# A change to a kernel

A Trainium2 kernel in Tile for eight cores. Each change is traced through the code before it is run; then its result is given, and at the end why.

## The inputs

From the reference program:

~~~python
D_MODEL = 1024
BATCH = 1
SEQ = 1024
DEPTH = 2
CHUNK = 64
N_META = 16
N_MIXERS = 2
EPS = 1e-6
GLA_HEADS = 4
GLA_KEY = D_MODEL // 2
GLA_DK = GLA_KEY // GLA_HEADS
GLA_DV = D_MODEL // GLA_HEADS
GLA_GATE_RANK = 16
GLA_TAU = 16.0
GLA_IN = 2 * GLA_KEY + 2 * D_MODEL
ATT_HEADS = 8
ATT_HEAD_DIM = D_MODEL // ATT_HEADS
KV_LATENT = 256
IDX_HEADS = 8
IDX_DIM = 64
TOPK_MAX = 256
Q_BLOCK = 128
DSA_IN = ATT_HEADS * ATT_HEAD_DIM + KV_LATENT + IDX_HEADS * IDX_DIM + IDX_DIM + IDX_HEADS
REL_BUCKETS = 32
REL_MAX_DIST = 128
D_FF = -(-(8 * D_MODEL) // (3 * 256)) * 256
N_GLA = (DEPTH + 1) // 2
N_DSA = DEPTH // 2
kernel_name = "hybrid_gla_dsa_streaming_trunk"
_drawn_inputs = setup_float32
def setup_float32(seed: int = 0) -> dict:
    key = jax.random.key(0)
    ks = jax.random.split(key, 20)
    nrm = lambda k, shape, fan_in: jax.random.normal(k, shape, jnp.float32) * fan_in ** -0.5
    gain = lambda k, shape: 1.0 + 0.05 * jax.random.normal(k, shape, jnp.float32)
    return {
        "x": jax.random.normal(ks[0], (BATCH, SEQ, D_MODEL), jnp.float32),
        "meta": jax.random.normal(ks[1], (N_META, D_MODEL), jnp.float32),
        "norm_mix": gain(ks[2], (DEPTH, D_MODEL)),
        "norm_ffn": gain(ks[3], (DEPTH, D_MODEL)),
        "norm_final": gain(ks[4], (D_MODEL,)),
        "gla_w_in": nrm(ks[5], (N_GLA, D_MODEL, GLA_IN), D_MODEL),
        "gla_w_a1": nrm(ks[6], (N_GLA, D_MODEL, GLA_GATE_RANK), D_MODEL),
        "gla_w_a2": nrm(ks[7], (N_GLA, GLA_GATE_RANK, GLA_KEY), GLA_GATE_RANK),
        "gla_b_a": 0.1 * jax.random.normal(ks[8], (N_GLA, GLA_KEY), jnp.float32),
        "gla_g_out": gain(ks[9], (N_GLA, D_MODEL)),
        "gla_w_out": nrm(ks[10], (N_GLA, D_MODEL, D_MODEL), D_MODEL),
        "dsa_w_in": nrm(ks[11], (N_DSA, D_MODEL, DSA_IN), D_MODEL),
        "dsa_g_kv": gain(ks[12], (N_DSA, KV_LATENT)),
        "dsa_w_uk": nrm(ks[13], (N_DSA, ATT_HEADS, KV_LATENT, ATT_HEAD_DIM), KV_LATENT),
        "dsa_w_uv": nrm(ks[14], (N_DSA, ATT_HEADS, KV_LATENT, ATT_HEAD_DIM), KV_LATENT),
        "dsa_w_out": nrm(ks[15], (N_DSA, ATT_HEADS * ATT_HEAD_DIM, D_MODEL), ATT_HEADS * ATT_HEAD_DIM),
        "rel_bias": 0.5 * jax.random.normal(ks[16], (REL_BUCKETS, ATT_HEADS), jnp.float32),
        "ffn_w_in": nrm(ks[17], (DEPTH, D_MODEL, 2 * D_FF), D_MODEL),
        "ffn_w_out": nrm(ks[18], (DEPTH, D_FF, D_MODEL), D_FF),
    }
def setup_float32(seed=0):
    import zlib
    import numpy as np
    out = dict(_drawn_inputs(seed))
    spreads = {}
    factors = {'dsa_g_kv': 6.639}
    for name, (base, spread) in spreads.items():
        noise = np.random.default_rng([zlib.crc32(name.encode()), seed]).standard_normal(out[name].shape)
        drawn = base * np.exp(spread * noise) if base else spread * noise
        out[name] = __import__('jax').numpy.asarray(drawn.astype(out[name].dtype))
    for name, factor in factors.items():
        out[name] = (out[name] * factor).astype(out[name].dtype)
    return out
def setup_inputs():
    return {k: jnp.asarray(v).astype(jnp.bfloat16) for k, v in setup_float32(0).items()}
~~~

## The kernel

This version passes the check below. Parts that the changes do not touch are left out, as marked.

~~~python
import ml_dtypes
import numpy as np
import concourse.bass as bass
import concourse.tile as tile
from concourse import mybir
F32 = mybir.dt.float32
F32R = mybir.dt.float32r
BF = mybir.dt.bfloat16
F16 = mybir.dt.float16
AF = mybir.ActivationFunctionType
ALU = mybir.AluOpType
AX = mybir.AxisListType
D = 1024
FF = 2816
EPS = 1e-6
NR = 12
BIG = 1.0e30
# ... lines 18 to 36 left out
def _constants():
# ... lines 38 to 44 left out
    per = np.zeros((8, 128, 4), np.float32)
# ... lines 46 to 50 left out
    kc = np.concatenate([1 + np.arange(1024) // 64, np.zeros(16)]).astype(np.float32)[None]
    rel = np.arange(2080) - 1039
    oh = (_rel_bucket(rel)[None, :] == np.arange(32)[:, None]).astype(ml_dtypes.bfloat16)
    return pack, per, kc, oh
def kernel(tc, ins, outs):
    nc = tc.nc
    V, S, G, T, Y = nc.vector, nc.scalar, nc.gpsimd, nc.tensor, nc.sync
    pack, per, kcv, oh = _constants()
# ... lines 59 to 66 left out
    gpid = G.partition_id()
    x, meta = ins["x"], ins["meta"]
    out = outs[0]
    import contextlib
    with contextlib.ExitStack() as top:
        cst = top.enter_context(tc.sbuf_pool(name="cst", bufs=1))
        ffp = top.enter_context(tc.sbuf_pool(name="ffp", bufs=4))
        wk = top.enter_context(tc.sbuf_pool(name="wk", bufs=1))
        dram = top.enter_context(tc.tile_pool(name="dram", bufs=1, space=bass.MemoryType.DRAM))
        def ctile(shape, dt, name):
            return cst.tile(shape, dt, name=name)
# ... lines 78 to 80 left out
        def refine(pool, y, m, shape, tg):
            t = pool.tile(shape, F32, name="nt" + tg)
            V.tensor_tensor(t[:], y, y, ALU.mult)
            V.scalar_tensor_tensor(t[:], t[:], -0.5, m, ALU.mult, ALU.mult)
            V.scalar_tensor_tensor(y, t[:], 1.5, y, ALU.add, ALU.mult)
        cp = ctile([128, 386], F32, "cp")
        ident, umat, jmat, ind = cp[:, 0:128], cp[:, 128:256], cp[:, 256:384], cp[:, 384:386]
        percore = ctile([128, 4], F32, "percore")
        qch, is_a, is_b = percore[:, 0:1], percore[:, 1:2], percore[:, 2:3]
        identb = ctile([128, 128], BF, "identb")
        identh = ctile([128, 128], F16, "identh")
        jb = ctile([128, 128], BF, "jb")
        onesf = ctile([128, 128], F32, "onesf")
        onesr = ctile([128, 128], F32R, "onesr")
# ... lines 95 to 100 stand in the diff
            pa2 = st.enter_context(tc.sbuf_pool(name="pa2", bufs=2))
            ps = st.enter_context(tc.psum_pool(name="psA", bufs=1))
            xr = pa.tile([128, 4, D], BF, name="xr")
            mr = pa.tile([16, D], BF, name="mr")
            for t in range(4):
                Y.dma_start(out=xr[:, t, :], in_=x[0, bass.ds(half * 512 + t * 128, 128), :])
            S.dma_start(out=cp[:], in_=pack_d[:, :])
            S.dma_start(out=mr[:], in_=meta[:, :])
            gv = pa.tile([34, 128], BF, name="gv")
# ... lines 110 to 114 left out
            for b in range(2):
                sl = slice(4 * b, 4 * b + 4)
                Y.dma_start(out=wkv[:, sl, 0:128], in_=w3[:, sl, bass.ds(hd * 128 + 512, 128)])
                Y.dma_start(out=wkv[:, sl, 128:384], in_=w3[:, sl, bass.ds(hd * 256 + 1024, 256)])
# ... lines 119 to 123 left out
            G.dma_start(out=wa2[0:16, :], in_=ins["gla_w_a2"][0])
            G.dma_start(out=wa2[16:17, :], in_=ins["gla_b_a"][:, :])
# ... lines 126 to 131 left out
            Y.dma_start(out=gob[:], in_=ins["gla_g_out"][0:1, :].to_broadcast([128, 256]))
            xo = pa.tile([128, D], BF, name="xo")
            mo = pa.tile([2, D], BF, name="mo")
# ... lines 135 to 137 left out
            wgo = cst.tile([128, 8, D], BF, name="wgo", tag="wo")
            Y.dma_start(out=wgo[:], in_=ins["gla_w_out"][0].rearrange("(k p) c -> p k c", p=128))
            V.tensor_copy(identb[:], ident)
            V.tensor_copy(identh[:], ident)
            V.tensor_copy(jb[:], jmat)
            st.enter_context(tc.manual_schedule(engines={mybir.EngineType.PE, mybir.EngineType.Activation}))
            gps = ps.tile([128, 34], BF, name="gps", tag="m", bufs=2)
            T.transpose(gps[:], gv[:], identb[0:34, 0:34])
            V.tensor_copy(gT[:, 0:34], gps[:])
            hh = pa.tile([128, 8, 528], BF, name="hh")
            hl = pa.tile([128, 8, 528], BF, name="hl")
            kvp = [ps.tile([128, 400], F32, name=f"kvp{t}", tag=f"kv{t}") for t in range(4)]
            def kv_mm(ko):
                for src in (hh, hl):
                    for t in range(4):
                        T.matmul(
                            kvp[t][:],
                            src[:, ko, t * 128 : (t + 1) * 128],
                            wkv[:, ko, :],
                            start=ko == 0 and src is hh,
                            stop=ko == 7 and src is hl,
# ... lines 159 to 161 left out
            def square(t):
                n, src = (128, xr[:, t, :]) if t < 4 else (16, mr[:])
                junk = pa2.tile([128, D], F32, name="junk", tag="junk")
                S.activation(junk[0:n, :], src, AF.Square, accum_out=ss[0:n, t : t + 1])
            for ko in range(8):
                tp = ps.tile([128, 528], BF, name="tp", tag="a", bufs=2)
                for t in range(4):
                    T.transpose(tp[:, t * 128 : (t + 1) * 128], xr[:, t, ko * 128 : (ko + 1) * 128], identb[:])
                T.transpose(tp[:, 512:528], mr[:, ko * 128 : (ko + 1) * 128], identb[0:16, 0:16])
                S.activation(hh[:, ko, :], tp[:], AF.Copy, scale=gT[:, ko : ko + 1])
                V.scalar_tensor_tensor(hl[:, ko, :], tp[:], gT[:, ko : ko + 1], hh[:, ko, :], ALU.mult, ALU.subtract)
# ... lines 173 to 182 left out
            V.tensor_scalar(ms[:], ss[:], 1.0 / D, EPS, ALU.mult, ALU.add)
            S.activation(rs[:], ms[:], AF.Ln)
            S.activation(rs[:], rs[:], AF.Exp, scale=-0.5)
            refine(pa, rs[:], ms[:], [128, 5], "a")
            V.tensor_tensor(rs2[:], rs[:], rs[:], ALU.mult)
            V.tensor_scalar(rs2n[:], rs2[:], 1.0 / 256.0, None, ALU.mult)
            def q_mm(qp, kos, c0, c1):
                for ko in kos:
                    for src in (hh, hl):
                        T.matmul(
                            qp,
                            wq[:, ko, :],
                            src[:, ko, c0:c1],
                            start=ko == 0 and src is hh,
                            stop=ko == 7 and src is hl,
                        )
            qp = ps.tile([128, 512], F32, name="qp", tag="m", bufs=2)
            q_mm(qp[:], range(2), 0, 512)
# ... lines 201 to 299 left out
            nm = pa.tile([16, 128], F32, name="nm")
# ... lines 301 to 331 left out
            def head_square(o, t, n):
                S.activation(ojk[0:n, :], o, AF.Square, accum_out=oss[0:n, t : t + 1])
            def head_scale(t0, t1, n):
                m, y, q = om[0:n, t0:t1], oy[0:n, t0:t1], ot[0:n, t0:t1]
                for t in range(t0, t1):
                    V.tensor_scalar(
                        om[0:n, t : t + 1], oss[0:n, t : t + 1], rs2n[0:n, t : t + 1], EPS, ALU.mult, ALU.add
                    )
                S.activation(y, m, AF.Ln)
                S.activation(y, y, AF.Exp, scale=-0.5)
# ... lines 342 to 344 left out
                V.scalar_tensor_tensor(y, q, 1.5, y, ALU.add, ALU.mult)
            def head_gate(o, t, n):
                f = pa2.tile([128, 256], F32, name="ogf", tag="ogf", bufs=3)
                g2 = pa2.tile([128, 2, 256], F16, name="ogh", tag="ogh", bufs=3)
                V.scalar_tensor_tensor(f[0:n, :], o, oy[0:n, t : t + 1], srg[0:n, t, :], ALU.mult, ALU.mult)
                S.copy(g2[0:n, 0, :], f[0:n, :])
                V.tensor_tensor(g2[0:n, 1, :], f[0:n, :], g2[0:n, 0, :], ALU.subtract)
                return g2
            def flip(t, n, g2):
                tpc = ps.tile([128, 4, 128], F16, name="tpc", tag="m", bufs=2)
                for a in range(2):
                    for e in range(2):
                        T.transpose(tpc[:, a * 2 + e, 0:n], g2[0:n, a, e * 128 : (e + 1) * 128], identh[0:n, 0:n])
                s0, s1, w0, w = (2 * t, 2 * t + 2, 0, 64) if n == 128 else (0, 8, 64, 2)
                V.tensor_copy(
                    comb[:, s0:s1, :, :, w0 : w0 + w].rearrange("p s a e w -> p (a e) s w"),
                    tpc[:, :, 0:n].rearrange("p q (s w) -> p q s w", w=w),
# ... lines 362 to 367 left out
            V.scalar_tensor_tensor(cb[:], mine[:, 256:257], is_b, is_a, ALU.mult, ALU.add)
            V.tensor_scalar(sin[:], smeta[:], cb[:], None, ALU.mult)
            V.scalar_tensor_tensor(sin[:], mine[:, 0:256], is_b, sin[:], ALU.mult, ALU.add)
            op = [ps.tile([128, 256], F32, name=f"op{t}", tag=f"kv{t}") for t in range(4)]
            V.tensor_copy(loc[:, 7, :], sfin[:, 0:256])
            for c in range(8):
                V.scalar_tensor_tensor(loc[:, c, :], sin[:], cum[:, c : c + 1], loc[:, c, :], ALU.mult, ALU.add)
# ... lines 375 to 380 left out
            for k2 in range(4):
                tp = ps.tile([128, 2, 132], BF, name="tpo", tag="m", bufs=2)
                for k in range(2):
                    ko = 2 * k2 + k
                    T.transpose(tp[:, k, 0:128], xo[:, ko * 128 : (ko + 1) * 128], identb[:])
                    T.transpose(tp[:, k, 128:130], mo[:, ko * 128 : (ko + 1) * 128], identb[0:2, 0:2])
                S.copy(hT[:, 2 * k2 : 2 * k2 + 2, :, 0:64], tp[:, :, 0:128].rearrange("p k (a b) -> p k a b", a=2))
                for a in range(2):
                    S.copy(hT[:, 2 * k2 : 2 * k2 + 2, a, 64:66], tp[:, :, 128:130])
# ... lines 390 to 397 left out
            ogr = wk.tile([128, 8, 264], F16, name="ogr")
            with tc.collective(replica_groups=GROUPS, shared_outs=[ogr[:]], sems=1) as cc:
                inc = cc.remote_dma_broadcast_einops(
                    ogr[:],
# ... lines 402 to 405 left out
                cc.wait_inc(cc.sems[0], inc, acquire=[ogr[:]])
        hT2 = hT[:].rearrange("p k a b -> p k (a b)")
        pw1 = top.enter_context(tc.sbuf_pool(name="pw1", bufs=1))
        pw2 = tc.alloc_tile_pool(name="pw2", bufs=1, side="right")
        wd = pw2.tile([128, 8, 1864], BF, name="wd")
        src = ins["dsa_w_in"][0].rearrange("(k p) c -> p k c", p=128)
# ... lines 412 to 417 left out
        kc = pw1.tile([128, 1040], F32, name="kc")
        bias = pw1.tile([128, 8, 1040], BF, name="bias")
        ukT = pw1.tile([128, 8, 2, 128], BF, name="ukT")
        tabd = dram.tile([8, 2080], BF, name="tabd")
        def load_dsa():
            for r in range(2):
                Y.dma_start(out=wkd[:, :, r * 64 : r * 64 + 64], in_=src[:, :, 1792:1856])
            Y.dma_start(out=wd[:, :, 1280:1864], in_=src[:, :, 1280:1864])
            Y.dma_start(out=wd[:, :, 0:1280], in_=src[:, :, 0:1280])
# ... lines 427 to 484 stand in the diff
            w = ffp.tile([128, 8, 2, 256], BF, name="fw", tag="fw")
            src = ins["ffn_w_in"][i].rearrange("(k p) c -> p k c", p=128)
            Y.dma_start(out=w[:, :, 0, :], in_=src[:, :, j * 256 : (j + 1) * 256])
            Y.dma_start(out=w[:, :, 1, :], in_=src[:, :, FF + j * 256 : FF + (j + 1) * 256])
            w2 = ffp.tile([128, 2, D], BF, name="fw2", tag="fw2")
            Y.dma_start(
                out=w2[:], in_=ins["ffn_w_out"][i, j * 256 : (j + 1) * 256, :].rearrange("(a p) c -> p a c", p=128)
            )
            return w, w2
        fl = []
        for j in range(11):
            fl.append(ffn_load(0, j))
            if j == 4:
                load_dsa()
        G.dma_start(out=ohs[:], in_=oh_d[:, :])
        G.dma_start(out=rb[:], in_=ins["rel_bias"][:, :])
        with tc.sbuf_pool(name="pc", bufs=1) as pc, tc.sbuf_pool(name="pc2", bufs=3) as pc2, tc.psum_pool(
            name="psC", bufs=1
# ... lines 503 to 517 stand in the diff
                                w2[:, a, m * 128 : (m + 1) * 128],
                                src[:, a, :],
                                start=b not in started,
                                stop=j == 10 and a == 1 and src is lo,
                                skip_group_check=True,
                            )
                            started.add(b)
            for c in range(5):
                tb = ps.tile([8, 416], F32, name="tb", tag="sp", padded_shape=[8, 512])
                T.matmul(tb[:], rb[:], ohs[:, c * 416 : (c + 1) * 416], start=True, stop=True)
                V.tensor_copy(tabs[:, c * 416 : (c + 1) * 416], tb[:])
            G.dma_start(out=tabd[:], in_=tabs[:])
            for blk in range(2):
                off = (960 - 512 * blk) - gpid * 64
                for c0, w, d in ((0, 1024, 16), (1024, 16, 0)):
# ... lines 533 to 536 left out
                    G.dma_start(out=bias[blk * 64 : blk * 64 + 64, :, c0 : c0 + w], in_=srcb)
            for h in range(8):
                for e in range(2):
                    tp = ps.tile([128, 128], BF, name="tpu", tag="sp")
                    T.transpose(tp[:], uk[:, h, e, :], identb[:])
                    V.tensor_copy(ukT[:, h, e, :], tp[:])
            pend = []
            for j in range(11):
                w = fl[j][0]
                gu = [ps.tile([128, 2, 132], F32, name=f"gu{s}", tag=f"gu{s}", bufs=2) for s in range(2)]
                for s in range(2):
                    for a in range(2):
                        for i, src in enumerate((hh, hl)):
                            for ko in range(8):
                                T.matmul(
                                    gu[s][:, a, :],
                                    w[:, ko, s, a * 128 : (a + 1) * 128],
                                    src[:, ko, :],
                                    start=ko == 0 and i == 0,
                                    stop=ko == 7 and i == 1,
                                )
# ... lines 558 to 564 stand in the diff
                pend.append((j, ahi, alo))
                if len(pend) > 1:
# ... lines 567 to 601 stand in the diff
                    inc = cc.remote_dma_broadcast_einops(
# ... lines 603 to 609 stand in the diff
                            cpz[:, e, :],
                            wd[:, ko, 1024 + e * 128 : 1152 + e * 128],
                            hh[:, ko, :],
                            start=ko == 0,
                            stop=ko == 7,
# ... lines 615 to 627 stand in the diff
                        cs[:, e, :], cpz[:, e, :], gT[:, 32 + e : 33 + e], cy[:], ALU.mult, ALU.mult
                    )
                with tc.collective(replica_groups=GROUPS, shared_outs=[call[:]], sems=1) as cc:
                    inc = cc.remote_dma_broadcast_einops(
# ... lines 632 to 652 stand in the diff
                        for i, s in enumerate((hh, hl)):
                            T.matmul(
                                wp[b * 64 : b * 64 + 64, :],
                                s[:, ko, b * 66 : b * 66 + 64],
                                wd[:, ko, 1856:1864],
                                start=ko == 0 and i == 0,
# ... lines 659 to 690 stand in the diff
                    for ko in range(8):
                        T.matmul(
                            qp[:], wd[:, ko, h * 128 : (h + 1) * 128], hv[0][:, ko], start=ko == 0, stop=ko == 7
                        )
                    S.copy(qs[:, h, :], qp[:].rearrange("p a b -> p (a b)"))
                for h in range(8):
                    qp = ps.tile([128, 2, 128], F32, name="qpl", tag="pj", bufs=2)
                    for e in range(2):
                        T.matmul(qp[:, e, :], ukT[:, h, e, :], qs[:, h, :], start=True, stop=True)
                    S.activation(qlat[:, :, h, :], qp[:], AF.Copy, scale=128.0**-0.5)
# ... lines 701 to 742 stand in the diff
                V.tensor_tensor(eq[:], eq[:], m8[:], ALU.add)
                thr = pd.tile([128, 1], F32, name="thr")
                V.tensor_reduce(thr[:], eq[:], AX.X, ALU.max)
                V.tensor_tensor(thr[:], thr[:], lob[:], ALU.max)
                V.tensor_scalar(negm[:], sc[:], thr[:], -BIG, ALU.is_lt, ALU.mult)
# ... lines 748 to 754 stand in the diff
                                qlat[:, e, h, :],
                                cv5[:, :, e, w0 : w0 + ww],
                                start=e == 0,
                                stop=False,
                            )
# ... lines 760 to 818 stand in the diff
            pg = st.enter_context(tc.sbuf_pool(name="pg", bufs=1))
            pg2 = st.enter_context(tc.sbuf_pool(name="pg2", bufs=3))
            ps = st.enter_context(tc.psum_pool(name="psG", bufs=1))
            gnf = pg.tile([128, D], BF, name="gnf")
            Y.dma_start(out=gnf[:], in_=ins["norm_final"][:].unsqueeze(0).to_broadcast([128, D]))
            for b in range(2):
                ap = ps.tile([128, 4, 128], F32, name="apF", tag="gu0", bufs=2)
                for mm in range(4):
                    m = 4 * b + mm
                    for kk in range(8):
                        T.matmul(
                            ap[:, mm, :],
                            wdo[:, kk, m * 128 : (m + 1) * 128],
                            oT[:, kk, :],
                            start=kk == 0,
                            stop=kk == 7,
                        )
                V.tensor_tensor(
# ... lines 837 to 839 left out
                    ALU.add,
                )
            hh = pg.tile([128, 8, 128], F16, name="hhg")
            norm_T(pg, ps, "sp", h3, 24, 128, False, hh, None, "g")
            act_set("silu_and_others")
            hrow = pg.tile([128, D], F32, name="hrow")
            for b in range(2):
                tr = ps.tile([128, 512], F32, name="tr", tag="sp")
# ... lines 848 to 850 left out
            acc = ps.tile([128, 2, 512], F32, name="accG")
            def down2(j, act):
                w2 = fl2[j][1]
                for a in range(2):
                    for n in range(2):
                        T.matmul(
                            acc[:, n, :],
# ... lines 858 to 863 left out
            for j in range(11):
                w = fl2[j][0]
                gu = [ps.tile([128, 2, 128], F32, name=f"gv{s}", tag=f"gu{s}", bufs=2) for s in range(2)]
                for s in range(2):
                    for a in range(2):
                        for ko in range(8):
                            T.matmul(
                                gu[s][:, a, :],
                                w[:, ko, s, a * 128 : (a + 1) * 128],
                                hh[:, ko, :],
# ... lines 874 to 880 left out
                pend.append((j, act))
# ... lines 882 to 885 left out
            V.tensor_tensor(hrow[:], hrow[:], acc[:].rearrange("p a b -> p (a b)"), ALU.add)
            fsq = pg.tile([128, D], F32, name="fsq")
            fs = pg.tile([128, 1], F32, name="fs")
            S.activation(fsq[:], hrow[:], AF.Square, accum_out=fs[:])
            fy = pg.tile([128, 1], F32, name="fy")
            V.tensor_scalar(fy[:], fs[:], 1.0 / D, EPS, ALU.mult, ALU.add)
            S.activation(fy[:], fy[:], AF.Ln)
            S.activation(fy[:], fy[:], AF.Exp, scale=-0.5)
            ob = pg.tile([128, D], BF, name="ob")
            V.scalar_tensor_tensor(ob[:], hrow[:], fy[:], gnf[:], ALU.mult, ALU.mult)
            oall = pg.tile([128, 8, D], BF, name="oall")
# ... lines 897 to 904 left out
~~~

## The check

Each version is built for the chip and then run in the instruction-level simulator with its race detector on. The run must end, and the outputs must be finite and agree with the reference within bounds. A version can fail by a data race, a semaphore race, a deadlock, NaN or inf, wrong values, a read of memory that it has not written, or a refusal by the build. The simulator fills memory that was never written with NaN and refuses most reads of bytes that still belong to an earlier tile. Tile gives a tile its slot at its first write; tiles of one tag take their slots in the order in which the code first writes them, while other ready work may be reordered; a deadlock over slots is found when the kernel is built.

## Change 1, to the kernel above

~~~diff
--- before.py
+++ after.py
@@ -95,6 +95,14 @@
         V.memset(onesf[:], 1.0)
         V.tensor_copy(onesr[:], onesf[:])
         gT = ctile([128, 36], F32, "gT")
+        mhalf = ctile([128, 132], F32, "mhalf")
+        V.memset(mhalf[:], -0.5)
+        halves = ctile([128, NR + 1], F32, "halves")
+        for i in range(NR + 1):
+            G.memset(halves[:, i : i + 1], 0.5 ** (i + 1))
+        io8 = ctile([128, 8], F32, "io8")
+        for i in range(8):
+            G.memset(io8[:, i : i + 1], 255.0 - i)
         hT = wk.tile([128, 8, 2, 66], F32, name="hT")
         with contextlib.ExitStack() as st:
             pa = st.enter_context(tc.sbuf_pool(name="pa", bufs=1))
@@ -427,58 +435,53 @@
             Y.dma_start(out=uk[:], in_=ins["dsa_w_uk"][0].rearrange("h (e p) d -> p h e d", p=128))
             Y.dma_start(out=uv[:], in_=ins["dsa_w_uv"][0].rearrange("h (e p) d -> p h e d", p=128))
             Y.dma_start(out=kc[:], in_=kc_d[0:1, :].to_broadcast([128, 1040]))
-        with tc.psum_pool(name="psB", bufs=1) as ps:
-            acc = ps.tile([128, 3, 512], F32, name="accB")
-            rv = ogr[:].rearrange("p r (a e w) -> p r a e w", a=2, e=2)
-            for m in range(8):
-                o = acc[:, m // 3, (m % 3) * 132 : (m % 3) * 132 + 132]
-                for kk in range(8):
-                    for a in range(2):
-                        T.matmul(
-                            o,
-                            wgo[:, kk, m * 128 : (m + 1) * 128],
-                            rv[:, 2 * (kk // 2) : 2 * (kk // 2) + 2, a, kk % 2, :],
-                            start=kk == 0 and a == 0,
-                            stop=kk == 7 and a == 1,
-                        )
-            for b in range(3):
-                n = 3 if b < 2 else 2
-                V.tensor_tensor(
-                    hT2[:, 3 * b : 3 * b + n, :],
-                    hT2[:, 3 * b : 3 * b + n, :],
-                    acc[:, b, 0 : n * 132].rearrange("p (a w) -> p a w", a=n),
-                    ALU.add,
-                )
-        def norm_T(pool, ps, ps_tag, src, gcol, ntok, precise, hi_out, lo_out, tg):
+        def acc_banks(ps, nm):
+            t = [ps.tile([128, 512], F32, name=f"{nm}{b}", tag=f"acc{b}") for b in range(3)]
+            return t, [
+                t[b][:, 0 : n * 132].rearrange("p (a w) -> p a w", a=n) for b, n in enumerate((3, 3, 2))
+            ]
+        psbc = top.enter_context(tc.psum_pool(name="psBC", bufs=1))
+        accBt, accB = acc_banks(psbc, "accB")
+        rv = ogr[:].rearrange("p r (a e w) -> p r a e w", a=2, e=2)
+        for m in range(8):
+            o = accBt[m // 3][:, (m % 3) * 132 : (m % 3) * 132 + 132]
+            for kk in range(8):
+                for a in range(2):
+                    T.matmul(
+                        o,
+                        wgo[:, kk, m * 128 : (m + 1) * 128],
+                        rv[:, 2 * (kk // 2) : 2 * (kk // 2) + 2, a, kk % 2, :],
+                        start=kk == 0 and a == 0,
+                        stop=kk == 7 and a == 1,
+                    )
+        def norm_T(pool, ps, ps_tag, src, gcol, ntok, precise, hi_out, lo_out, tg, add=None):
             big = dict(tag="rl", bufs=2) if tg == "d" else {}
             sq = pool.tile([128, 8, ntok], F32R, name="sq" + tg, **big)
             hg = pool.tile([128, 8, ntok], F32, name="hg" + tg, **big)
-            S.activation(sq[:, 0:4, :], src[:, 0:4, :], AF.Square)
-            V.tensor_tensor(sq[:, 4:8, :], src[:, 4:8, :], src[:, 4:8, :], ALU.mult)
-            for k2 in range(4):
+            sp = ps.tile([128, ntok], F32, name="sp" + tg, tag=ps_tag, bufs=2 if ps_tag == "pj" else 1)
+            for b, (k0, k1) in enumerate(((0, 3), (3, 6), (6, 8))):
+                n = k1 - k0
+                if add is not None:
+                    V.tensor_tensor(src[:, k0:k1, :], src[:, k0:k1, :], add[b], ALU.add)
+                S.activation(sq[:, k0:k1, :], src[:, k0:k1, :], AF.Square)
                 G.tensor_tensor(
-                    hg[:, 2 * k2 : 2 * k2 + 2, :],
-                    src[:, 2 * k2 : 2 * k2 + 2, :],
-                    gT[:, gcol + 2 * k2 : gcol + 2 * k2 + 2].unsqueeze(2).to_broadcast([128, 2, ntok]),
+                    hg[:, k0:k1, :],
+                    src[:, k0:k1, :],
+                    gT[:, gcol + k0 : gcol + k1].unsqueeze(2).to_broadcast([128, n, ntok]),
                     ALU.mult,
                 )
-            sp = ps.tile([128, ntok], F32, name="sp" + tg, tag=ps_tag, bufs=2 if ps_tag == "pj" else 1)
-            for k in range(8):
-                T.matmul(sp[:], onesr[:], sq[:, k, :], start=k == 0, stop=k == 7)
+                for k in range(k0, k1):
+                    T.matmul(sp[:], onesr[:], sq[:, k, :], start=k == 0, stop=k == 7)
             y = pool.tile([128, ntok], F32, name="y" + tg)
-            m = pool.tile([128, ntok], F32, name="m" + tg)
-            V.tensor_scalar(m[:], sp[:], 1.0 / D, EPS, ALU.mult, ALU.add)
-            S.activation(y[:], m[:], AF.Ln)
-            S.activation(y[:], y[:], AF.Exp, scale=-0.5)
-            if precise:
-                refine(pool, y[:], m[:], [128, ntok], tg)
+            V.tensor_scalar(y[:], sp[:], 1.0 / D, EPS, ALU.mult, ALU.add)
+            G.tensor_tensor(y[:], y[:], mhalf[:, 0:ntok], ALU.pow)
             yb = y[:].unsqueeze(1).to_broadcast([128, 2, ntok])
             for k2 in range(4):
                 sl = slice(2 * k2, 2 * k2 + 2)
                 if precise:
                     V.tensor_tensor(hg[:, sl, :], hg[:, sl, :], yb, ALU.mult)
                     S.copy(hi_out[:, sl, :], hg[:, sl, :])
-                    V.tensor_tensor(lo_out[:, sl, :], hg[:, sl, :], hi_out[:, sl, :], ALU.subtract)
+                    G.tensor_tensor(lo_out[:, sl, :], hg[:, sl, :], hi_out[:, sl, :], ALU.subtract)
                 else:
                     V.tensor_tensor(hi_out[:, sl, :], hg[:, sl, :], yb, ALU.mult)
         def ffn_load(i, j):
@@ -503,15 +506,15 @@
         ) as ps:
             hh = pc.tile([128, 8, 132], F16, name="hhc")
             hl = pc.tile([128, 8, 132], BF, name="hlc")
-            norm_T(pc, ps, "sp", hT2, 16, 132, True, hh, hl, "c")
-            acc = ps.tile([128, 3, 512], F32, name="accC")
+            norm_T(pc, ps, "sp", hT2, 16, 132, True, hh, hl, "c", add=accB)
+            accCt, accC = acc_banks(psbc, "accC")
             started = set()
             def down(j, hi, lo):
                 w2 = fl[j][1]
                 for a in range(2):
                     for m in range(8):
                         b = m // 3
-                        o = acc[:, b, (m % 3) * 132 : (m % 3) * 132 + 132]
+                        o = accCt[b][:, (m % 3) * 132 : (m % 3) * 132 + 132]
                         for src in (hi, lo):
                             T.matmul(
                                 o,
@@ -558,7 +561,7 @@
                 sg = pc2.tile([128, 2, 132], F32, name="sg", tag="sg")
                 S.activation(sg[:], gu[0][:], AF.Silu)
                 V.tensor_tensor(sg[:], sg[:], gu[1][:], ALU.mult)
-                ahi = pc2.tile([128, 2, 132], BF, name="ahi", tag="ahi")
+                ahi = pc2.tile([128, 2, 132], F16, name="ahi", tag="ahi")
                 alo = pc2.tile([128, 2, 132], BF, name="alo", tag="alo")
                 S.copy(ahi[:], sg[:])
                 V.tensor_tensor(alo[:], sg[:], ahi[:], ALU.subtract)
@@ -567,35 +570,31 @@
                     down(*pend.pop(0))
             act_set(LNEXP)
             down(*pend.pop(0))
-            for b in range(3):
-                n = 3 if b < 2 else 2
-                V.tensor_tensor(
-                    hT2[:, 3 * b : 3 * b + n, :],
-                    hT2[:, 3 * b : 3 * b + n, :],
-                    acc[:, b, 0 : n * 132].rearrange("p (a w) -> p a w", a=n),
-                    ALU.add,
-                )
         oT = wk.tile([128, 8, 128], F16, name="oT")
         wdo = cst.tile([128, 8, D], BF, name="wdo", tag="wo")
         Y.dma_start(out=wdo[:], in_=ins["dsa_w_out"][0].rearrange("(k p) c -> p k c", p=128))
+        PIECES = ((0, 512, 0, 64), (512, 512, 66, 64), (1024, 16, 64, 2))
         with contextlib.ExitStack() as st:
             pd = st.enter_context(tc.sbuf_pool(name="pd", bufs=1))
             hh = pd.tile([128, 8, 132], F16, name="hhd")
             hl = pd.tile([128, 8, 132], BF, name="hld")
             hv = [t[:].rearrange("p k (a b) -> p k a b", a=2)[:, :, :, 0:64] for t in (hh, hl)]
-            kall = pd.tile([128, 8, 264], BF, name="kall")
+            kall = pd.tile([128, 8, 264], F16, name="kall")
             call = pd.tile([128, 8, 264], F16, name="call")
             qlat = pd.tile([128, 2, 8, 128], F16, name="qlat")
             crow = pd.tile([128, 9, 256], F16, name="crow")
             sc = pd.tile([128, 1040], F32, name="sc")
             negm = pd.tile([128, 1040], F32, name="negm")
-            with tc.psum_pool(name="psD", bufs=1) as ps:
-                norm_T(pd, ps, "pj", hT2, 8, 132, True, hh, hl, "d")
+            V.tensor_scalar(negm[:], kc[:], qch, -BIG, ALU.is_gt, ALU.mult)
+            with tc.psum_pool(name="psD", bufs=1) as ps, tc.manual_schedule(
+                engines={mybir.EngineType.PE, mybir.EngineType.Activation}
+            ):
+                norm_T(pd, ps, "pj", hT2, 8, 132, True, hh, hl, "d", add=accC)
                 kp = ps.tile([128, 132], F32, name="kp", tag="pj", bufs=2)
-                for ko in range(8):
-                    for i, s in enumerate((hh, hl)):
+                for i, s in enumerate((hh, hl)):
+                    for ko in range(8):
                         T.matmul(kp[:], wkd[:, ko, :], s[:, ko, :], start=ko == 0 and i == 0, stop=ko == 7 and i == 1)
-                ks = pd.tile([128, 2, 132], BF, name="ks")
+                ks = pd.tile([128, 2, 132], F16, name="ks")
                 S.copy(ks[:, 0, :], kp[:])
                 V.tensor_tensor(ks[:, 1, :], kp[:], ks[:, 0, :], ALU.subtract)
                 with tc.collective(replica_groups=GROUPS, shared_outs=[kall[:]], sems=1) as cc:
@@ -603,7 +602,26 @@
                         kall[:], ks[:].rearrange("p a w -> p (a w)"), remote_sem=cc.sems[0], repeat="R p f -> S p R f"
                     )
                     cc.wait_inc(cc.sems[0], inc, acquire=[kall[:]])
-                cpz = ps.tile([128, 2, 132], F32, name="cpz", tag="pj", bufs=2)
+                qa = pd.tile([128, 4, 128], F16, name="qa")
+                qb = pd.tile([128, 4, 128], F16, name="qb")
+                def idx_q(j):
+                    qp = ps.tile([128, 2, 64], F32, name="qpi", tag="pj", bufs=2)
+                    for i in range(2):
+                        for ko in range(8):
+                            T.matmul(
+                                qp[:],
+                                wd[:, ko, 1280 + j * 128 : 1408 + j * 128],
+                                hv[i][:, ko],
+                                start=ko == 0 and i == 0,
+                                stop=ko == 7 and i == 1,
+                            )
+                    qpf = qp[:].rearrange("p a b -> p (a b)")
+                    S.copy(qa[0:64, j, :], qpf[0:64, :])
+                    S.copy(qb[64:128, j, :], qpf[64:128, :])
+                    V.tensor_tensor(qa[64:128, j, :], qpf[0:64, :], qa[0:64, j, :], ALU.subtract)
+                    V.tensor_tensor(qb[0:64, j, :], qpf[64:128, :], qb[64:128, j, :], ALU.subtract)
+                idx_q(0)
+                cpz = ps.tile([128, 2, 132], F32, name="cpz", tag="cp")
                 for e in range(2):
                     for ko in range(8):
                         T.matmul(
@@ -615,13 +633,13 @@
                         )
                 csq = pd.tile([128, 2, 132], F32R, name="csq")
                 S.activation(csq[:], cpz[:], AF.Square)
+                idx_q(1)
                 cps = ps.tile([128, 132], F32, name="cps", tag="pj", bufs=2)
                 for e in range(2):
                     T.matmul(cps[:], onesr[:], csq[:, e, :], start=e == 0, stop=e == 1)
                 cy = pd.tile([128, 132], F32, name="cy")
                 V.tensor_scalar(cy[:], cps[:], 1.0 / 256.0, EPS, ALU.mult, ALU.add)
-                S.activation(cy[:], cy[:], AF.Ln)
-                S.activation(cy[:], cy[:], AF.Exp, scale=-0.5)
+                G.tensor_tensor(cy[:], cy[:], mhalf[:, 0:132], ALU.pow)
                 cs = pd.tile([128, 2, 132], F16, name="cs")
                 for e in range(2):
                     V.scalar_tensor_tensor(
@@ -632,21 +650,8 @@
                         call[:], cs[:].rearrange("p a w -> p (a w)"), remote_sem=cc.sems[0], repeat="R p f -> S p R f"
                     )
                     cc.wait_inc(cc.sems[0], inc, acquire=[call[:]])
-                qi = pd.tile([128, 2, 4, 128], BF, name="qi")
-                for j in range(4):
-                    qp = ps.tile([128, 2, 64], F32, name="qpi", tag="pj", bufs=2)
-                    for ko in range(8):
-                        for i in range(2):
-                            T.matmul(
-                                qp[:],
-                                wd[:, ko, 1280 + j * 128 : 1408 + j * 128],
-                                hv[i][:, ko],
-                                start=ko == 0 and i == 0,
-                                stop=ko == 7 and i == 1,
-                            )
-                    qpf = qp[:].rearrange("p a b -> p (a b)")
-                    S.copy(qi[:, 0, j, :], qpf)
-                    V.tensor_tensor(qi[:, 1, j, :], qpf, qi[:, 0, j, :], ALU.subtract)
+                idx_q(2)
+                idx_q(3)
                 wp = ps.tile([128, 8], F32, name="wp", tag="pj", bufs=2)
                 for b in range(2):
                     for ko in range(8):
@@ -659,32 +664,32 @@
                                 stop=ko == 7 and i == 1,
                             )
                 ws = pd.tile([128, 8], F32, name="ws")
-                V.tensor_scalar(ws[:], wp[:], 8.0**-0.5 * 0.125, None, ALU.mult)
+                V.tensor_scalar(ws[:], wp[:], 8.0**-0.5 * 0.125 * 2.0**-40, None, ALU.mult)
                 kv5 = kall[:].rearrange("p r (a w) -> p r a w", a=2)
-                for j in range(4):
-                    spp = [
-                        ps.tile([128, 1040], F32, name=f"spp{s}", tag="sc", bufs=2, padded_shape=[128, 1536])
-                        for s in range(2)
-                    ]
-                    for c0, n, w0, ww in ((0, 512, 0, 64), (512, 512, 66, 64), (1024, 16, 64, 2)):
-                        for i, (qa, ka) in enumerate(((0, 0), (1, 0), (0, 1))):
-                            for s in range(2):
-                                r0 = s * 64
-                                T.matmul(
-                                    spp[s][:, c0 : c0 + n],
-                                    qi[r0 : r0 + 64, qa, j, :],
-                                    kv5[r0 : r0 + 64, :, ka, w0 : w0 + ww],
-                                    start=i == 0,
-                                    stop=i == 2,
-                                )
-                    for s in range(2):
-                        h = 2 * j + s
-                        rl = pd.tile([128, 1040], F32, name="rl", tag="rl", bufs=2)
-                        S.activation(rl[:], spp[s][:], AF.Relu)
-                        if h == 0:
-                            V.tensor_scalar(sc[:], rl[:], ws[:, 0:1], None, ALU.mult)
-                        else:
-                            V.scalar_tensor_tensor(sc[:], rl[:], ws[:, h : h + 1], sc[:], ALU.mult, ALU.add)
+                for h in range(8):
+                    spp = ps.tile([128, 1040], F32, name="spp", tag="sc", bufs=2, padded_shape=[128, 1536])
+                    j, r0 = h // 2, (h % 2) * 64
+                    for c0, n, w0, ww in PIECES:
+                        T.matmul(
+                            spp[:, c0 : c0 + n],
+                            (qa, qb)[h % 2][:, j, :],
+                            kv5[:, :, 0, w0 : w0 + ww],
+                            start=True,
+                            stop=False,
+                        )
+                        T.matmul(
+                            spp[:, c0 : c0 + n],
+                            (qa, qb)[h % 2][r0 : r0 + 64, j, :],
+                            kv5[r0 : r0 + 64, :, 1, w0 : w0 + ww],
+                            start=False,
+                            stop=True,
+                        )
+                    rl = pd.tile([128, 1040], F32, name="rl", tag="rl", bufs=2)
+                    S.activation(rl[:], spp[:], AF.Relu)
+                    if h == 0:
+                        V.tensor_scalar(sc[:], rl[:], ws[:, 0:1], None, ALU.mult)
+                    else:
+                        V.scalar_tensor_tensor(sc[:], rl[:], ws[:, h : h + 1], sc[:], ALU.mult, ALU.add)
                 qs = pd.tile([128, 8, 128], F16, name="qs")
                 for h in range(8):
                     qp = ps.tile([128, 2, 64], F32, name="qpa", tag="pj", bufs=2)
@@ -701,42 +706,35 @@
                 pw2.release()
                 pl = st.enter_context(tc.sbuf_pool(name="pl", bufs=1, side="right", reuse_waits="tile"))
                 lg = pl.tile([128, 8, 1040], F32, name="lg")
-                negx = negm
-                V.tensor_scalar(negx[:], kc[:], qch, -BIG, ALU.is_gt, ALU.mult)
                 lo0 = pd.tile([128, 1], F32, name="lo0")
                 hi0 = pd.tile([128, 1], F32, name="hi0")
                 V.tensor_reduce(lo0[:], sc[:], AX.X, ALU.min)
-                V.tensor_tensor_reduce(sc[:], sc[:], negx[:], 1.0, -3.0e38, ALU.add, ALU.max, accum_out=hi0[:])
-                st2 = pd.tile([128, 2, NR + 1], F32, name="st2")
+                V.tensor_tensor_reduce(sc[:], sc[:], negm[:], 1.0, -3.0e38, ALU.add, ALU.max, accum_out=hi0[:])
+                st2 = pd.tile([128, NR + 1], F32, name="st2")
                 wid = pd.tile([128, 1], F32, name="wid")
                 V.tensor_tensor(wid[:], hi0[:], lo0[:], ALU.subtract)
-                for i in range(NR + 1):
-                    V.tensor_scalar(st2[:, 0, i : i + 1], wid[:], 0.5 ** (i + 1), None, ALU.mult)
-                V.tensor_scalar(st2[:, 1, :], st2[:, 0, :], 2.0, None, ALU.mult)
-                mid = pd.tile([128, 1], F32, name="mid")
-                V.tensor_tensor(mid[:], lo0[:], st2[:, 0, 0:1], ALU.add)
+                V.tensor_scalar(st2[:], halves[:], wid[:], None, ALU.mult)
+                mid = [pd.tile([128, 3], F32, name=f"mid{i}") for i in range(2)]
+                V.tensor_tensor(mid[0][:, 0:1], lo0[:], st2[:, 0:1], ALU.add)
                 cnt = pd.tile([128, 1], F32, name="cnt")
-                gg = pd.tile([128, 1], F32, name="gg")
                 cj = pd.tile([128, 1040], BF, name="cj")
                 for i in range(NR):
-                    V.tensor_scalar(cj[:], sc[:], mid[:], 0.0, ALU.is_ge, ALU.add, accum_out=cnt[:])
-                    V.tensor_scalar(gg[:], cnt[:], 255.5, st2[:, 1, i + 1 : i + 2], ALU.is_ge, ALU.mult)
-                    V.scalar_tensor_tensor(
-                        mid[:], gg[:], st2[:, 0, i + 1 : i + 2], mid[:], ALU.subtract, ALU.add
-                    )
+                    m, m2 = mid[i % 2], mid[(i + 1) % 2]
+                    G.tensor_tensor(m[:, 1:2], m[:, 0:1], st2[:, i + 1 : i + 2], ALU.subtract)
+                    G.tensor_tensor(m[:, 2:3], m[:, 0:1], st2[:, i + 1 : i + 2], ALU.add)
+                    V.tensor_scalar(cj[:], sc[:], m[:, 0:1], -255.5, ALU.is_ge, ALU.add, accum_out=cnt[:])
+                    V.tensor_scalar(m2[:, 0:1], cnt[:], m[:, 1:2], m[:, 2:3], ALU.max, ALU.min)
+                mid = mid[NR % 2][:, 0:1]
                 hib = pd.tile([128, 1], F32, name="hib")
                 lob = pd.tile([128, 1], F32, name="lob")
-                V.tensor_tensor(hib[:], mid[:], st2[:, 0, NR : NR + 1], ALU.add)
-                V.tensor_tensor(lob[:], mid[:], st2[:, 0, NR : NR + 1], ALU.subtract)
+                V.tensor_tensor(hib[:], mid, st2[:, NR : NR + 1], ALU.add)
+                V.tensor_tensor(lob[:], mid, st2[:, NR : NR + 1], ALU.subtract)
                 V.tensor_scalar(cj[:], sc[:], hib[:], 0.0, ALU.is_ge, ALU.add, accum_out=cnt[:])
                 tmp = pd.tile([128, 1040], F32, name="tmp", tag="rl", bufs=2)
                 V.tensor_scalar(tmp[:], sc[:], hib[:], -BIG, ALU.is_ge, ALU.mult)
                 V.tensor_tensor(tmp[:], tmp[:], sc[:], ALU.add)
                 m8 = pd.tile([128, 8], F32, name="m8")
                 V.max(m8[:], tmp[:])
-                io8 = pd.tile([128, 8], F32, name="io8")
-                for i in range(8):
-                    V.memset(io8[:, i : i + 1], 255.0 - i)
                 eq = pd.tile([128, 8], F32, name="eq")
                 V.tensor_scalar(cnt[:], cnt[:], 248.0, None, ALU.max)
                 V.tensor_scalar(eq[:], io8[:], cnt[:], -2.0 * BIG, ALU.not_equal, ALU.mult)
@@ -748,7 +746,7 @@
                 cv5 = call[:].rearrange("p r (e w) -> p r e w", e=2)
                 for h in range(8):
                     lp = ps.tile([128, 1040], F32, name="lp", tag="sc", bufs=2, padded_shape=[128, 1536])
-                    for c0, n, w0, ww in ((0, 512, 0, 64), (512, 512, 66, 64), (1024, 16, 64, 2)):
+                    for c0, n, w0, ww in PIECES:
                         for e in range(2):
                             T.matmul(
                                 lp[:, c0 : c0 + n],
@@ -760,59 +758,81 @@
                         T.matmul(lp[:, c0 : c0 + n], jb[:], bias[:, h, c0 : c0 + n], start=False, stop=True)
                     S.copy(lg[:, h, :], lp[:])
                 cn = pl.tile([128, 2, 1040], F16, name="cn")
-                for c0, n, w0, ww in ((0, 512, 0, 64), (512, 512, 66, 64), (1024, 16, 64, 2)):
+                for c0, n, w0, ww in PIECES:
                     for e in range(2):
-                        G.tensor_copy(
-                            cn[:, e, c0 : c0 + n].rearrange("p (r w) -> p r w", r=8), cv5[:, :, e, w0 : w0 + ww]
-                        )
-                for kt in range(8):
+                        S.copy(cn[:, e, c0 : c0 + n].rearrange("p (r w) -> p r w", r=8), cv5[:, :, e, w0 : w0 + ww])
+                for kt in range(9):
+                    n = 128 if kt < 8 else 16
                     tp = ps.tile([128, 256], F16, name="tpc", tag="pj", bufs=2)
                     for e in range(2):
-                        T.transpose(tp[:, e * 128 : (e + 1) * 128], cn[:, e, kt * 128 : (kt + 1) * 128], identh[:])
-                    S.copy(crow[:, kt, :], tp[:])
-                tp = ps.tile([128, 256], F16, name="tpc", tag="pj", bufs=2)
-                for e in range(2):
-                    T.transpose(tp[0:16, e * 128 : (e + 1) * 128], cn[:, e, 1024:1040], identh[:])
-                S.copy(crow[0:16, 8, :], tp[0:16, :])
-            with tc.psum_pool(name="psE", bufs=2) as ps, tc.sbuf_pool(name="pe2", bufs=2) as pe2:
-                for h in range(8):
+                        T.transpose(
+                            tp[0:n, e * 128 : (e + 1) * 128], cn[:, e, kt * 128 : kt * 128 + n], identh[:]
+                        )
+                    S.copy(crow[0:n, kt, :], tp[0:n, :])
+            with tc.psum_pool(name="psE", bufs=2) as ps, tc.sbuf_pool(name="pe2", bufs=2) as pe2, tc.manual_schedule(
+                engines={mybir.EngineType.PE}
+            ):
+                def soft(h):
                     mx = pe2.tile([128, 1], F32, name="mx", tag="mx")
                     V.tensor_tensor_reduce(
                         lg[:, h, :], lg[:, h, :], negm[:], 1.0, -3.0e38, ALU.add, ALU.max, accum_out=mx[:]
                     )
                     nmx = pe2.tile([128, 1], F32, name="nmx", tag="nmx")
                     V.tensor_scalar(nmx[:], mx[:], -1.0, None, ALU.mult)
-                    pr = pe2.tile([128, 1040], F16, name="pr", tag="pr")
+                    pr = pe2.tile([128, 1040], F16, name="pr", tag="pr", bufs=3)
                     sm = pe2.tile([128, 1], F32, name="sm", tag="sm")
                     S.activation(pr[:], lg[:, h, :], AF.Exp, bias=nmx[:, 0:1], accum_out=sm[:])
                     ri = pe2.tile([128, 1], F32, name="ri", tag="ri")
                     V.reciprocal(ri[:], sm[:])
-                    V.tensor_scalar(pr[:], pr[:], ri[:], None, ALU.mult)
-                    pt = ps.tile([128, 9, 128], F16, name="pt", tag="pt")
-                    for kt in range(8):
-                        T.transpose(pt[:, kt, :], pr[:, kt * 128 : (kt + 1) * 128], identh[:])
-                    T.transpose(pt[0:16, 8, :], pr[:, 1024:1040], identh[:])
-                    ptS = pe2.tile([128, 9, 128], F16, name="ptS", tag="ptS")
-                    V.tensor_copy(ptS[:, 0:4, :], pt[:, 0:4, :])
-                    S.copy(ptS[:, 4:8, :], pt[:, 4:8, :])
-                    V.tensor_copy(ptS[0:16, 8, :], pt[0:16, 8, :])
-                    up = ps.tile([128, 2, 128], F32, name="up", tag="up")
+                    dg = pe2.tile([128, 128], F16, name="dgr", tag="dgr", bufs=3)
+                    V.tensor_scalar(dg[:], identh[:], ri[:], None, ALU.mult)
+                    return pr, dg
+                def turn(h, pr, dg):
+                    pts = pe2.tile([128, 9, 128], F16, name="ptS", tag="ptS")
+                    for b in range(3):
+                        kts = range(4 * b, min(4 * b + 4, 9))
+                        pt = ps.tile([128, 4, 128], F32, name="pt", tag="pt", bufs=4)
+                        n = 128 if b < 2 else 16
+                        for kt in kts:
+                            T.matmul(
+                                pt[0:n, kt - 4 * b, :], pr[:, kt * 128 : kt * 128 + n], dg[:], start=True, stop=True
+                            )
+                        (V.tensor_copy if b == 0 else S.copy)(
+                            pts[0:n, 4 * b : 4 * b + len(kts), :], pt[0:n, 0 : len(kts), :]
+                        )
+                    return pts
+                def mix(h, pts):
+                    up = ps.tile([128, 3, 128], F32, name="up", tag="up", bufs=2)
                     for e in range(2):
                         for kt in range(9):
                             n = 128 if kt < 8 else 16
                             T.matmul(
                                 up[:, e, :],
                                 crow[0:n, kt, e * 128 : (e + 1) * 128],
-                                ptS[0:n, kt, :],
+                                pts[0:n, kt, :],
                                 start=kt == 0,
                                 stop=kt == 8,
                             )
                     us = pe2.tile([128, 2, 128], F16, name="us", tag="us")
-                    S.copy(us[:], up[:])
-                    ov = ps.tile([128, 128], F32, name="ov", tag="ov")
+                    S.copy(us[:], up[:, 0:2, :])
+                    return us
+                def out_v(h, us):
+                    ov = ps.tile([128, 128], F32, name="ov", tag="ov", bufs=2)
                     for e in range(2):
                         T.matmul(ov[:], uv[:, h, e, :], us[:, e, :], start=e == 0, stop=e == 1)
                     V.tensor_copy(oT[:, h, :], ov[:])
+                s = [soft(0), soft(1)]
+                tt = turn(0, *s[0])
+                uu = None
+                for h in range(8):
+                    if h + 2 < 8:
+                        s.append(soft(h + 2))
+                    nxt = turn(h + 1, *s[h + 1]) if h + 1 < 8 else None
+                    u_new = mix(h, tt)
+                    if uu is not None:
+                        out_v(h - 1, uu)
+                    tt, uu = nxt, u_new
+                out_v(7, uu)
         h3 = wk.tile([128, 8, 128], F32, name="h3")
         fl2 = [ffn_load(1, j) for j in range(11)]
         with contextlib.ExitStack() as st:
~~~

### Trace

1. Hunks, in order.
 - Constants `mhalf`, `halves`, `io8` in `cst`.
 - `psB` becomes `psBC` on `top`, with tags `acc0..2`. `norm_T` gains `add`, works in three blocks and uses `pow`.
 - `psC`: accumulator taken from `psBC`; `ahi` becomes F16; the final add moves into the next `norm_T`.
 - `psD`: manual order for PE and Activation; `ks`/`kall` F16; `qa`/`qb` replace `qi`; new tag `cp`; `ws` scaled by 2^-40; one `spp` per head.
 - Threshold search: `mid` pair, clamp in place of compare.
 - `cn` copies move to ScalarE; nine-trip `crow` loop.
 - `psE`: manual PE, `soft`/`turn`/`mix`/`out_v` pipeline, new tags and bufs.

2. Constants. `mhalf` is filled whole. `halves` has NR+1 = 13 columns, i = 0..12 all written. `io8` gets 8 columns. All are F32 in SBUF and written before use. The three tiles hold 528+52+32 = 612 bytes a partition, which is small.

3. First accumulator. `o = accBt[m // 3]`: m = 0 gives bank 0 columns 0–131, m = 4 bank 1 columns 132–263, m = 7 bank 2 columns 132–263. Each m closes its group (`stop=kk == 7 and a == 1`) before the next `start` in the same bank. The Trainium skill's PSUM page says a `first_mm` clears bits and not data, so finished columns survive. The views hold 3, 3 and 2 blocks of 132 and match `hT2[:, k0:k1, :]`.

4. `norm_T`. The blocks (0,3),(3,6),(6,8) cover k = 0..7. For each block V adds, S squares, G scales, then PE accumulates; `start=k == 0`, `stop=k == 7` is one group across blocks. `y` is mean plus EPS, positive, and raised to `mhalf` = -0.5. G touches only SBUF here: `hg`, `y`, `lo_out`; `sp` is read by V. Two F32 SBUF tensors go into `pow`; the Trainium skill does not say that GpSimd lacks it. With `add=None` (call "g") `src` is not altered.

5. `accC` takes tags `acc0..2` after `accB`. Each `accB` bank's last reader is the V add in `norm_T` "c", which needs nothing from `down`, so no slot cycle forms. `down` uses one `start` per bank through `started`; later columns find clear bits and overwrite, the idiom in the PSUM page. Its result is read by `norm_T(... "d", add=accC)`, which also updates `hT2` for later users. The removed add is thus replaced once, not lost.

6. PSUM totals. `psC`: `sp` 1 + `gu0` 2 + `gu1` 2 + `psBC` 3 = 8 banks. `psD`: `pj` 2 + `cp` 1 + `sc` 2×3 = 9, and `psBC` stays entered on `top`. Is that over eight? If pools reserve every tag for their whole life, yes, and `psE` (4+2+2) and `psG` (7) would exceed too. But a tile gets its slot at first write from a free pool. At `psD`, `accC` is finished after the three adds, and `cpz` after `cs`, before `spp` is first written in PE order. Live at once: `accC` 3 + `pj` 2 + `cp` 1 = 6, then `pj` 2 + `sc` 6 = 8. By lifetime it fits; whether unused tags keep their banks is not shown, so this stays the open risk.

7. Manual order in `psD`. `pj` has two buffers, taken first by sp, kp, qpi0, qpi1, cps, qpi2, qpi3, wp. At qpi0 the sp slot must be free; V reads it for `y`, already required by kp. At cps the qpi0 slot is freed by two S copies and two V subtracts, with S copies ahead of the later S work. `csq` precedes `idx_q(1)`'s copies in S order, and needs only `cpz`, which PE issued earlier. `cps` needs `csq` and follows it. No queue waits on something behind itself.

8. `qa`/`qb` layout. `qa[0:64]` is the high part of the even head and `qa[64:128]` its residue; `qb` is mirrored. `wkd` repeats the key columns at 0–63 and 64–127, so both halves of `kall` carry the same keys. The K=128 matmul gives hi·khi + lo·khi, and the second, rows `r0:r0+64`, gives hi·klo. For h = 0, r0 = 0 with `qa`; h = 5: j = 2, r0 = 64 with `qb`; h = 7: j = 3. All three old products are kept. The V subtract has both inputs starting at one partition, one in PSUM and one in SBUF, so the two-PSUM-inputs limit is not met. Pieces of 512, 512 and 16 stay in separate banks.

9. The search. `accum_out=cnt[:]` with `-255.5` and `ALU.add`: is the constant a seed, or added to each element? If a seed, cnt = count - 255.5, at least 0.5 in size. If per element, it would always drive the clamp down, giving wrong values. The old line uses 0.0, which does not distinguish them. The scale `2.0**-40` makes mid ± step far below 0.5, which fits only the seed reading; the Trainium skill does not say. Under it, count ≥ 256 picks `m[:, 2:3]` and less picks `m[:, 1:2]`, equal to the old `gg` step. Trips: i = 0 uses `st2[:, 1:2]`, i = 6 column 7, i = 11 column 12, all written. After 12 trips `mid[0]` holds the result. Columns 1 and 2 are written by G before V reads them, with Tile's dependencies on the tile.

10. Positive scaling keeps the ranking of scores, and F32 holds values near 1e-13 well. `lo0` is still taken before the mask. `negm` is written early from `kc`, read in the max, then overwritten after its use. `thr` and `io8` logic are unchanged.

11. `cn` is copied by S, then transposed; for kt = 8, n = 16 and `cn[:, e, 1024:1040]` lands in `crow[0:16, 8]`, the rows `mix` reads.

12. `turn`. The matmul of `pr` block against diagonal `dg` gives pr[q,k]·ri[q], the normalised transpose. A `pt` tile is 4×128 F32, one bank. b = 0,1 take four blocks of 128; b = 2 takes kt = 8 with n = 16. `mix` reads `pts[0:16, 8]`, written. The unwritten third block of `up` is not read: `up[:, 0:2, :]`.

13. `psE` buffers. `pr` and `dg` have 3: at h = 0, `soft(2)` takes the third while 1 waits; at h = 1, `soft(3)` reuses slot 0, whose reader `turn(0)` is earlier on PE. `ptS` has 2: `turn(h+1)` reuses the tile read by `mix(h-1)`, already issued. `us` 2: `out_v(h-1)` precedes `mix(h+1)`. The last trip sets `nxt` None, and `out_v(7)` closes. No cycle.

14. Weighing: data flow, indices and orders agree with the old computation. The riskiest items are the PSUM banks of step 6 (a refusal if all tags are held), then the seed of step 9. For the first, lifetime at first write closes it: the new `spp` write comes after the last reads of `accC` and `cpz`. The forecast is a pass, with a space refusal as the main alternative.

Verdict before the run: it passes the check (chance of passing: 64 in 100).

### Result

The version was refused by the build.

~~~text
ValueError: Not enough space for pool "psD" with 18 kb per partition, max_allocated=0 in MemoryType.PSUM. There was 5 banks left
Pool allocated at kernel.py:659
~~~

## Trying a fix

Step 6 names this fault, then wrongly dismisses it: psD's nine banks are the message's 18 kb, and psBC's three leave its "5 banks". Pools reserve every tag. A repair must close psBC and the cp bank before sc opens; that also frees psE's eight and psG's seven.

~~~diff
--- before.py
+++ after.py
@@ -441,5 +441,6 @@
                 t[b][:, 0 : n * 132].rearrange("p (a w) -> p a w", a=n) for b, n in enumerate((3, 3, 2))
             ]
-        psbc = top.enter_context(tc.psum_pool(name="psBC", bufs=1))
+        bcs = contextlib.ExitStack()
+        psbc = bcs.enter_context(tc.psum_pool(name="psBC", bufs=1))
         accBt, accB = acc_banks(psbc, "accB")
         rv = ogr[:].rearrange("p r (a e w) -> p r a e w", a=2, e=2)
@@ -587,5 +588,6 @@
             negm = pd.tile([128, 1040], F32, name="negm")
             V.tensor_scalar(negm[:], kc[:], qch, -BIG, ALU.is_gt, ALU.mult)
-            with tc.psum_pool(name="psD", bufs=1) as ps, tc.manual_schedule(
+            ps = bcs.enter_context(tc.psum_pool(name="psD", bufs=1))
+            with contextlib.ExitStack() as dst, tc.manual_schedule(
                 engines={mybir.EngineType.PE, mybir.EngineType.Activation}
             ):
@@ -666,4 +668,6 @@
                 ws = pd.tile([128, 8], F32, name="ws")
                 V.tensor_scalar(ws[:], wp[:], 8.0**-0.5 * 0.125 * 2.0**-40, None, ALU.mult)
+                bcs.close()
+                ps = dst.enter_context(tc.psum_pool(name="psD2", bufs=1))
                 kv5 = kall[:].rearrange("p r (a w) -> p r a w", a=2)
                 for h in range(8):
~~~

psBC with the first psD needs 3 + 3 = 6 banks; psD2 then needs 2 + 6 = 8, psE 8 and psG 7, with psBC gone. Every use of accC and cpz precedes the close in the code, so reuse waits point backwards. New risks are opening a PSUM pool inside the manual order, and faults that the refusal hid: SBUF space for pe2, GpSimd pow, and the -255.5 seed. A pass is somewhat more likely than not. Chance of passing: 66 in 100.

The patched version passed the check.

The run confirms that the patch cures the fault for the check; the version was not run on a chip. `norm_T` stays in the manual order and `cp` keeps its own bank. Given up: `sc` and `lp` get their banks only in a second pool, opened after `wp`, so `spp` may wait for the closed pools' last readers. By the count, `psBC` must be closed before `sc` is reserved, but closing a `cp` bank is not the only way: `cpz` could go back to `pj`, as before, and the tag would be gone.

## Why change 1 failed

The deciding rule comes from the message: a pool is charged when it is allocated for all its tags together, and an open pool keeps its banks, whether or not a tile lives in them.

There are two excesses. Without `psBC`, the nine banks of `psD` still exceed 8. Without `cp`, the remaining 8 still exceed what `psBC` leaves.

Before the change, `psB` ended with its `with`, `accC` lived in `psC`, and `cpz` used `pj`.

On a chip. The build refuses this version, so no program exists and nothing reaches a chip.

The trace in hindsight. Step 6 had the right sums, then dropped them: "But a tile gets its slot at first write from a free pool." That rule places tiles in the slots of their own pool. It does not let one open pool use the banks of another, nor one tag the slots of a different tag.

The code showed this beforehand: `psBC` is entered on `top` and nothing closes it before `psD`. Step 14 repeated the lifetime argument.

Step 6 was right that `psE` and `psG` would not fit beside `psBC` either; the run stopped before them. `bcs.close()` removes both conflicts.

Step 9 left the `-255.5` seed open. The patched version keeps those lines and passes, which supports the seed reading. It also keeps `pow` on Pool, from step 4, and the build and the simulator accept it.

To carry over. When a change moves a PSUM pool to an outer scope, adds a tag, or raises `bufs` or a tile's size, add up banks per tag times `bufs` for every pool open at once and compare with 8. Tile lifetimes do not reduce that sum.
